# A change to a kernel

A Trainium2 kernel in Tile for eight cores. Each change is traced through the code before it is run; then its result is given, and at the end why.

## The inputs

From the reference program:

~~~python
D_MODEL = 2048
BATCH = 1
SEQ = 256
DEPTH = 1
N_META = 16
HEAD_DIM = 128
FOX_HEADS = 8
SB_HEADS = 8
FOX_WIDTH = FOX_HEADS * HEAD_DIM
SB_WIDTH = SB_HEADS * HEAD_DIM
D_FF = 5632
Q_BLOCK = 128
RMS_EPS = 1e-6
FFN_RESIDUAL_WEIGHT = 0.5
FORGET_BIAS_INIT = 3.0
IN_SIZES = [FOX_WIDTH, FOX_WIDTH, FOX_WIDTH, FOX_HEADS,
            SB_WIDTH, SB_WIDTH, SB_WIDTH,
            D_MODEL, D_MODEL]
IN_PROJ_WIDTH = sum(IN_SIZES)
IN_SPLIT_POINTS = [int(v) for v in np.cumsum(IN_SIZES)[:-1]]
kernel_name = "hybrid_fox_stickbreak_macaron"
_drawn_inputs = setup_float32
def setup_float32(seed: int = 0) -> dict:
    key = jax.random.key(0)
    ks = jax.random.split(key, 20)
    f32 = jnp.float32
    nrm = lambda k, shape, fan_in: jax.random.normal(k, shape, f32) * (fan_in ** -0.5)
    gain = lambda k, shape: 1.0 + 0.02 * jax.random.normal(k, shape, f32)
    return {
        "x": jax.random.normal(ks[0], (BATCH, SEQ, D_MODEL), f32),
        "meta_tokens": jax.random.normal(ks[1], (N_META, D_MODEL), f32),
        "ffn1_norm": gain(ks[2], (DEPTH, D_MODEL)),
        "ffn1_w_gate": nrm(ks[3], (DEPTH, D_MODEL, D_FF), D_MODEL),
        "ffn1_w_up": nrm(ks[4], (DEPTH, D_MODEL, D_FF), D_MODEL),
        "ffn1_w_down": nrm(ks[5], (DEPTH, D_FF, D_MODEL), D_FF),
        "mix_norm": gain(ks[6], (DEPTH, D_MODEL)),
        "w_in": nrm(ks[7], (DEPTH, D_MODEL, IN_PROJ_WIDTH), D_MODEL),
        "b_forget": FORGET_BIAS_INIT + 0.1 * jax.random.normal(ks[8], (DEPTH, FOX_HEADS), f32),
        "fox_q_norm": gain(ks[9], (DEPTH, FOX_HEADS, HEAD_DIM)),
        "fox_k_norm": gain(ks[10], (DEPTH, FOX_HEADS, HEAD_DIM)),
        "w_branch_fox": nrm(ks[11], (DEPTH, FOX_WIDTH, D_MODEL), FOX_WIDTH),
        "w_branch_sb": nrm(ks[12], (DEPTH, SB_WIDTH, D_MODEL), SB_WIDTH),
        "w_out": nrm(ks[13], (DEPTH, D_MODEL, D_MODEL), D_MODEL),
        "ffn2_norm": gain(ks[14], (DEPTH, D_MODEL)),
        "ffn2_w_gate": nrm(ks[15], (DEPTH, D_MODEL, D_FF), D_MODEL),
        "ffn2_w_up": nrm(ks[16], (DEPTH, D_MODEL, D_FF), D_MODEL),
        "ffn2_w_down": nrm(ks[17], (DEPTH, D_FF, D_MODEL), D_FF),
    }
def setup_float32(seed=0):
    import zlib
    import numpy as np
    out = dict(_drawn_inputs(seed))
    spreads = {}
    factors = {'ffn1_norm': 6.221,
     'mix_norm': 5.869,
     'b_forget': 19.374,
     'fox_q_norm': 8.0,
     'fox_k_norm': 8.0,
     'ffn2_norm': 7.493}
    for name, (base, spread) in spreads.items():
        noise = np.random.default_rng([zlib.crc32(name.encode()), seed]).standard_normal(out[name].shape)
        drawn = base * np.exp(spread * noise) if base else spread * noise
        out[name] = __import__('jax').numpy.asarray(drawn.astype(out[name].dtype))
    for name, factor in factors.items():
        out[name] = (out[name] * factor).astype(out[name].dtype)
    return out
def setup_inputs():
    return {k: jnp.asarray(v).astype(jnp.bfloat16) for k, v in setup_float32(0).items()}
~~~

## The kernel

This version passes the check below. Lines that stand in the diff are not repeated here, as marked.

~~~python
import concourse.bass as bass
import concourse.tile as tile
from concourse import mybir
BF = mybir.dt.bfloat16
F32 = mybir.dt.float32
I32 = mybir.dt.int32
ACT = mybir.ActivationFunctionType
OP = mybir.AluOpType
AX = mybir.AxisListType
ALL = ("core_a", "core_b", "hbm")
EPS = 1e-6
L = 272
NEG = -1.0e30
SCALE = 128 ** -0.5
def input_shard_spec():
    d2 = (None, None, ALL)
    d1 = (None, ALL)
    return {
        "ffn1_w_gate": d2, "ffn1_w_up": d2, "ffn1_w_down": d2,
        "ffn2_w_gate": d2, "ffn2_w_up": d2, "ffn2_w_down": d2,
        "w_branch_fox": d2, "w_branch_sb": d2, "w_out": d2,
        "mix_norm": d1, "ffn2_norm": d1, "b_forget": d1,
        "fox_q_norm": (None, ALL, None), "fox_k_norm": (None, ALL, None),
    }
def kernel(tc, ins, outs):
    nc = tc.nc
    pid = nc.sync.partition_id()
    pida = nc.scalar.partition_id()
    with tc.sbuf_pool(name="sb", bufs=1) as sp, tc.psum_pool(name="ps", bufs=8) as pp:
        shared = {}
        def sh(name, shape):
            shared[name] = sp.tile(shape, BF, name=name)
            return shared[name]
        ha = sh("ha", [128, 8, 2 * L])
        hb = sh("hb", [128, 8, 2 * L])
        hc = sh("hc", [128, 8, L])
        hd = sh("hd", [128, 4, L])
        hA = sh("hA", [128, 8, L])
        hB = sh("hB", [128, 8, L])
        oA = sh("oA", [128, 8, 256])
        oB = sh("oB", [128, 8, 256])
        xg = sh("xg", [128, 16, L])
        pr1 = sp.tile([128, 8, 3], F32, name="pr1")
        pr2 = sp.tile([128, 8, 2], F32, name="pr2")
        aps = [t[:] for t in shared.values()] + [pr1[:], pr2[:]]
        with tc.collective(replica_groups=[list(range(8))], shared_outs=aps, sems=24) as cc:
            with tc.manual_schedule():
                body(tc, nc, ins, outs, sp, pp, cc, pid, pida, shared, pr1, pr2)
def body(tc, nc, ins, outs, sp, pp, cc, pid, pida, S, pr1, pr2):
    V, A, P, G = nc.vector, nc.scalar, nc.tensor, nc.gpsimd
    ha, hb, hc, hd, hA, hB, oA, oB, xg = (S[n] for n in ("ha", "hb", "hc", "hd", "hA", "hB", "oA", "oB", "xg"))
    sems = list(cc.sems)
    def t(shape, dt, name, tag=None, bufs=None):
        kw = {}
        if tag:
            kw["tag"] = tag
        if bufs:
            kw["bufs"] = bufs
        return sp.tile(shape, dt, name=name, **kw)
    cnt = [0]
    def bank(dt=F32):
        cnt[0] += 1
        return pp.tile([128, 512 if dt == F32 else 1024], dt, name=f"pb{cnt[0]}", tag="bank")
    loads = []
    def load(dst, src, depth=4):
        i = nc.sync.dma_start(out=dst, in_=src)
        if len(loads) >= depth:
            tc.add_manual_dep(i.ins, loads[-depth].ins.name,
                              mybir.DependencyInfo(mybir.DependencyClass.Sync, mybir.DependencyReason.DATA),
                              reason="bound the loads in flight")
        loads.append(i)
        return i
    def bcast(dst, src, pat, sizes=None):
        s = sems.pop(0)
        kw = {"sizes": sizes} if sizes else {}
        inc = cc.remote_dma_broadcast_einops(dst, src, remote_sem=s, repeat=pat, **kw)
        return lambda: cc.wait_inc(s, inc, acquire=[dst])
    x = ins["x"]
    xv = x[0, :, :].rearrange("(t p) f -> p t f", p=128)
    xt = t([128, 2, 2048], BF, "xt", "x8")
# ... lines 81 to 89 stand in the diff
    onesb = t([128, 128], BF, "onesb")
    mfox = t([128, 128], F32, "mfox")
    msb = t([128, 128], BF, "msb")
    for idt in (ident, identf):
        G.memset(idt[:], 0.0)
        G.affine_select(out=idt[:], in_=idt[:], compare_op=OP.not_equal, fill=1.0, base=0, pattern=[[-1, 128]], channel_multiplier=1)
    V.memset(onesf[:], 1.0)
    V.memset(onesb[:], 1.0)
    G.memset(mfox[:], 0.0)
# ... lines 99 to 120 stand in the diff
        for w in w2:
            G.tensor_copy(w[:, :, 448:512], w[:, :, 896:960])
    def down_load(p):
        w = ins[f"{p}_w_down"][0, :, :].rearrange("(r q) n -> q r n", q=704)
        wr = ins[f"{p}_w_down"][0, :, :].rearrange("(r q) n -> r q n", q=704)
# ... lines 126 to 151 stand in the diff
    pmv = pm[:, 0:288].rearrange("p (k c) -> p k c", c=18)
# ... lines 153 to 159 stand in the diff
                P.transpose(px[:, k * 256 + tt * 128:k * 256 + tt * 128 + 128], xt[:, tt, (q * 4 + k) * 128:(q * 4 + k + 1) * 128], ident[:])
        for k in range(4):
            kk = q * 4 + k
            if k % 2 == 0:
# ... lines 164 to 175 stand in the diff
        t1 = t([128, n], F32, name + "t1", "nrt1%d" % n)
        if pre is not None:
            V.tensor_scalar(xe[:], src, pre, EPS, op0=OP.mult, op1=OP.add)
            src = xe[:]
        V.tensor_scalar(ti[:], src.bitcast(I32), 1, None, op0=OP.logical_shift_right)
        V.tensor_scalar(dst.bitcast(I32), ti[:], -1.0, float(0x5F3759DF), op0=OP.mult, op1=OP.add)
        for _ in range(3):
            V.tensor_tensor(t1[:], dst, dst, op=OP.mult)
# ... lines 184 to 241 stand in the diff
            for j in range(2):
                for r in range(8):
                    out.append((base + j, r, h[:, r, j * n:(j + 1) * n]))
        for r in range(8):
            out.append((4, r, hc[:, r, 0:n]))
# ... lines 247 to 258 stand in the diff
    V.tensor_scalar(gq[:, 0:2], sm[:, 0:2], 0.5, None, op0=OP.mult)
    V.tensor_tensor(gq[:, 2:3], sm[:, 4:5], sm[:, 5:6], op=OP.mult)
    V.tensor_scalar(gq[:, 3:4], sm[:, 6:7], -1.0, None, op0=OP.mult)
    pr = bank(BF)
    for m in range(2):
        P.transpose(pr[:, m * 272:m * 272 + 16], xmo[:, m * 128:(m + 1) * 128], ident[0:16, 0:16])
        for tt in range(2):
            P.transpose(pr[:, m * 272 + 16 + tt * 128:m * 272 + 144 + tt * 128], xo[:, tt, m * 128:(m + 1) * 128], ident[:])
    xres = t([128, 2, L], F32, "xres", "xres")
    xresg = t([128, 2, L], F32, "xresg", "hg")
    for m in range(2):
# ... lines 270 to 471 stand in the diff
        pb = [bank(), bank()]
        o = (oA, oB)[i]
        for s in range(2):
            for m in range(2):
                for r in range(8):
                    P.matmul(pb[s][:, m * 128:(m + 1) * 128], lhsT=wbr[s][:, r, m * 128:(m + 1) * 128], rhs=o[:, r, s * 128:(s + 1) * 128], start=r == 0, stop=r == 7)
        ms_ = t([128, 2, 128], BF, f"ms{i}", f"snd{i}")
        ta = t([128, 2, 128], F32, f"ta{i}", "inc0")
        tb = t([128, 2, 128], F32, f"tb{i}", "inc1")
        V.tensor_tensor(ta[:], pb[0][:, 0:256].rearrange("p (a b) -> p a b", a=2), sig[0][:, :, i * 128:(i + 1) * 128], op=OP.mult)
        V.tensor_tensor(tb[:], pb[1][:, 0:256].rearrange("p (a b) -> p a b", a=2), sig[1][:, :, i * 128:(i + 1) * 128], op=OP.mult)
        V.tensor_tensor(ms_[:], ta[:], tb[:], op=OP.add)
        waits.append(bcast(mg[i].rearrange("p r (a b) -> p r a b", a=2), ms_[:], "R p a b -> S p R a b"))
    for w in waits:
        w()
    pair_up(w2b)
    h2res = t([128, 2, 256], F32, "h2res", "tgt")
    xgf = xg[:].rearrange("p a b -> p (a b)")
    h2 = [xgf[:, i * 2048:(i + 1) * 2048].rearrange("p (r j f) -> p r j f", r=8, j=2) for i in range(2)]
    h2both = xgf[:, 0:4096].rearrange("p (h r j f) -> p r j h f", h=2, r=8, j=2)
    sqh2 = t([128, 2, 256], BF, "sqh2", "sqh")
    waits = []
    for i in range(2):
        po = bank()
        for m in range(2):
            for kk in range(16):
                r, j = kk // 2, kk % 2
                P.matmul(po[:, m * 128:(m + 1) * 128], lhsT=wo[:, kk, m * 128:(m + 1) * 128], rhs=mg[i][:, r, j * 128:(j + 1) * 128], start=kk == 0, stop=kk == 15)
        h2s = t([128, 2, 128], BF, f"h2s{i}", f"snd{i}")
        c0 = 16 + i * 128
        for m in range(2):
            V.scalar_tensor_tensor(h2s[:, m, :], po[:, m * 128:(m + 1) * 128], sm[:, 2 + m:3 + m], h1g[:, m, c0:c0 + 128], op0=OP.mult, op1=OP.add)
        waits.append(bcast(h2[i], h2s[:], "R p j f -> S p R j f"))
        V.tensor_tensor(h2res[:, :, i * 128:(i + 1) * 128], po[:, 0:256].rearrange("p (a b) -> p a b", a=2), h1res[:, :, c0:c0 + 128], op=OP.add)
        A.activation(sqh2[:, :, i * 128:(i + 1) * 128], h2res[:, :, i * 128:(i + 1) * 128], ACT.Square)
    pq = bank()
    for i in range(2):
        for m in range(2):
            P.matmul(pq[:, i:i + 1], lhsT=sqh2[:, m, i * 128:(i + 1) * 128], rhs=onesb[:, 0:1], start=m == 0, stop=m == 1)
    sown2 = t([128, 2], F32, "sown2")
    V.tensor_copy(sown2[:], pq[:, 0:2])
# ... lines 513 to 527 stand in the diff
        for m in range(2):
            P.transpose(pr_[:, m * 128:(m + 1) * 128], h2res[:, m, i * 128:(i + 1) * 128], identf[:])
        A.copy(res[:, i, :], pr_[:, 0:256])
    HT = hid_tiles(256)
    out = outs[0]
    for i in range(2):
        pd = bank()
        for q, (wt, r, ap) in enumerate(HT):
            P.matmul(pd[:, 0:256], lhsT=ap[:, i * 128:(i + 1) * 128], rhs=wd2[wt][:, r, :], start=q == 0, stop=q == 43)
        fo = t([128, 256], BF, f"fo{i}", f"snd{i}")
        V.scalar_tensor_tensor(fo[:], pd[:, 0:256], 0.5, res[:, i, :], op0=OP.mult, op1=OP.add)
        fin = (oA, oB)[i]
        bcast(fin[:], fo[:], "R p f -> S p R f")()
        nc.sync.dma_start(out=out[0, i * 128:(i + 1) * 128, :].rearrange("p (r f) -> p r f", r=8), in_=fin[:])
~~~

## The check

Each version is built for the chip and then run in the instruction-level simulator with its race detector on. The run must end, and the outputs must be finite and agree with the reference within bounds. A version can fail by a data race, a semaphore race, a deadlock, NaN or inf, wrong values, a read of memory that it has not written, or a refusal by the build. The simulator fills memory that was never written with NaN and refuses most reads of bytes that still belong to an earlier tile. Tile gives a tile its slot at its first write; tiles of one tag take their slots in the order in which the code first writes them, while other ready work may be reordered; a deadlock over slots is found when the kernel is built.

## Change 1, to the kernel above

~~~diff
--- before.py
+++ after.py
@@ -81,9 +81,14 @@
     xm = t([32, 2048], BF, "xm", "w4")
     nc.sync.dma_start(out=xm[0:16, :], in_=ins["meta_tokens"][:, :])
     nc.scalar.dma_start(out=xm[16:17, :], in_=ins["ffn1_norm"][:, :])
+    w1 = []
     for c in range(4):
-        e = nc.sync if c % 2 == 0 else nc.scalar
-        e.dma_start(out=xt[:, :, c * 512:(c + 1) * 512], in_=xv[:, :, c * 512:(c + 1) * 512])
+        (nc.sync if c else nc.scalar).dma_start(out=xt[:, :, c * 512:(c + 1) * 512], in_=xv[:, :, c * 512:(c + 1) * 512])
+        w = t([128, 4, 2, 256], BF, f"ffn1w1{c}", f"w1{c}")
+        for s, nm in enumerate(("ffn1_w_gate", "ffn1_w_up")):
+            nc.sync.dma_start(out=w[:, :, s, :], in_=ins[nm][0, c * 512:(c + 1) * 512, 0:256].rearrange("(k p) n -> p k n", p=128))
+        w1.append([w[:, k, :, :] for k in range(4)])
+    w1 = [k for c in w1 for k in c]
     ident = t([128, 128], BF, "ident")
     identf = t([128, 128], F32, "identf")
     onesf = t([128, 128], F32, "onesf")
@@ -99,22 +104,24 @@
     G.affine_select(out=mfox[:], in_=mfox[:], compare_op=OP.is_ge, fill=NEG, base=0, pattern=[[-1, 128]], channel_multiplier=1)
     G.memset(msb[:], 0.0)
     G.affine_select(out=msb[:], in_=msb[:], compare_op=OP.is_gt, fill=NEG, base=0, pattern=[[-1, 128]], channel_multiplier=1)
-    def gu1_load(p, tag):
-        wg, wu = ins[f"{p}_w_gate"], ins[f"{p}_w_up"]
+    def gu1_load(p):
         w1 = []
-        for c in range(4):
-            w = t([128, 4, 2, 256], BF, f"{p}w1{c}", f"{tag}{c}")
-            for s, src in enumerate((wg, wu)):
-                load(w[:, :, s, :], src[0, c * 512:(c + 1) * 512, 0:256].rearrange("(k p) n -> p k n", p=128))
-            w1.append(w)
+        for c in range(2):
+            w = t([128, 8, 2, 256], BF, f"{p}w1{c}", f"wqk{c}")
+            for h in range(2):
+                for s, nm in enumerate((f"{p}_w_gate", f"{p}_w_up")):
+                    r0 = c * 1024 + h * 512
+                    load(w[:, 4 * h:4 * h + 4, s, :], ins[nm][0, r0:r0 + 512, 0:256].rearrange("(k p) n -> p k n", p=128))
+            w1 += [w[:, k, :, :] for k in range(8)]
         return w1
     def gu2_load(p):
-        wg, wu = ins[f"{p}_w_gate"], ins[f"{p}_w_up"]
         w2 = []
         for c in range(4):
             w = t([128, 4, 960], BF, f"{p}w2{c}", f"w2{c}")
-            for s, src in enumerate((wg, wu)):
-                load(w[:, :, s * 512:s * 512 + 448], src[0, c * 512:(c + 1) * 512, 256:704].rearrange("(k p) n -> p k n", p=128))
+            for h in range(2):
+                for s, nm in enumerate((f"{p}_w_gate", f"{p}_w_up")):
+                    r0 = c * 512 + h * 256
+                    load(w[:, 2 * h:2 * h + 2, s * 512:s * 512 + 448], ins[nm][0, r0:r0 + 256, 256:704].rearrange("(k p) n -> p k n", p=128))
             w2.append(w)
         return w2
     def pair_up(w2):
@@ -126,26 +133,16 @@
         tiles = []
         for j in range(5):
             d = t([128, 8, 256], BF, f"{p}wd{j}", f"wd{j}")
-            load(d[:], w[j * 128:(j + 1) * 128, :, :])
+            for h in range(2):
+                load(d[:, 4 * h:4 * h + 4, :], w[j * 128:(j + 1) * 128, 4 * h:4 * h + 4, :])
             tiles.append(d)
         d = t([128, 4, 256], BF, f"{p}wdr", "wdr")
         for r in range(8):
-            load(d[r * 16:(r + 1) * 16, :, :], wr[r, 640:704, :].rearrange("(c p) n -> p c n", p=16), depth=8)
+            G.dma_start(out=d[r * 16:(r + 1) * 16, :, :], in_=wr[r, 640:704, :].rearrange("(c p) n -> p c n", p=16))
         tiles.append(d)
         return tiles
-    w1 = gu1_load("ffn1", "w1")
     w2 = gu2_load("ffn1")
     pair_up(w2)
-    xo = t([128, 2, 256], BF, "xo")
-    xmo = t([16, 256], BF, "xmo")
-    A.dma_start(out=xo[:], in_=xv[:, :, bass.ds(pida * 256, 256)])
-    A.dma_start(out=xmo[:], in_=ins["meta_tokens"][:, bass.ds(pida * 256, 256)])
-    small = t([128, 8], BF, "small")
-    A.dma_start(out=small[:, 0:2], in_=ins["mix_norm"][:, :].rearrange("a (m p) -> (a p) m", p=128))
-    A.dma_start(out=small[:, 2:4], in_=ins["ffn2_norm"][:, :].rearrange("a (m p) -> (a p) m", p=128))
-    A.dma_start(out=small[:, 4:5], in_=ins["fox_q_norm"][0, :, :].rearrange("a p -> p a"))
-    A.dma_start(out=small[:, 5:6], in_=ins["fox_k_norm"][0, :, :].rearrange("a p -> p a"))
-    A.dma_start(out=small[:, 6:7], in_=ins["b_forget"][:, :].broadcast_to([128, 1]))
     pm = bank(BF)
     for k in range(16):
         P.transpose(pm[:, 18 * k:18 * k + 17], xm[0:17, k * 128:(k + 1) * 128], ident[0:17, 0:17])
@@ -153,7 +150,9 @@
     g1 = t([128, 16], F32, "g1")
     V.tensor_copy(g1[:], pmv[:, :, 16])
     V.tensor_tensor(xg[:, :, 0:16], pmv[:, :, 0:16], g1[:].rearrange("p (k a) -> p k a", a=1).broadcast_to([128, 16, 16]), op=OP.mult)
-    for q in range(4):
+    S1c = t([128, 2, 4], F32, "S1c")
+    junk = oA[:].rearrange("p r f -> p (r f)")
+    def xpose(q):
         px = bank(BF)
         for k in range(4):
             for tt in range(2):
@@ -164,12 +163,9 @@
                 V.tensor_scalar(xg[:, kk, 16:L], px[:, k * 256:k * 256 + 256], g1[:, kk:kk + 1], None, op0=OP.mult)
             else:
                 A.activation(xg[:, kk, 16:L], px[:, k * 256:k * 256 + 256], ACT.Copy, scale=g1[:, kk:kk + 1])
-    S1 = t([128, 4], F32, "S1")
-    V.memset(S1[:], 1.0)
-    junk = oA[:].rearrange("p r f -> p (r f)")
-    for tt in range(2):
-        A.activation(junk, xt[:, tt, :], ACT.Square, accum_out=S1[:, tt:tt + 1])
-    A.activation(junk[0:16, :], xm[0:16, :], ACT.Square, accum_out=S1[0:16, 2:3])
+    def xsquare(q):
+        for tt in range(2):
+            A.activation(junk[:, 0:512], xt[:, tt, q * 512:(q + 1) * 512], ACT.Square, accum_out=S1c[:, tt, q:q + 1])
     def rsqrt(dst, src, n, name, pre=None):
         xe = t([128, n], F32, name + "xe", "nrxe%d" % n)
         ti = t([128, n], I32, name + "ti", "nrti%d" % n)
@@ -184,58 +180,67 @@
             V.scalar_tensor_tensor(t1[:], t1[:], -0.5, src, op0=OP.mult, op1=OP.mult)
             V.scalar_tensor_tensor(dst, t1[:], 1.5, dst, op0=OP.add, op1=OP.mult)
         return src
-    def spread(r, cols, name, width):
-        ps = bank()
+    def diags(r, cols, name):
+        out = []
         for i, (c, off, n) in enumerate(cols):
             d = t([128, 128], F32, f"{name}d{i}", f"diag{i}")
             V.tensor_scalar(d[:, 0:n], identf[:, 0:n], r[:, c:c + 1], None, op0=OP.mult)
-            P.matmul(ps[:, off:off + n], lhsT=onesf[:], rhs=d[:, 0:n], start=True, stop=True)
+            out.append((d, off, n))
+        return out
+    def spread(ds, name, width, places=None):
+        ps = None if places else bank()
         rb = t([128, width], F32, name, "rb", bufs=2)
-        A.copy(rb[:], ps[:, 0:width])
+        for i, (d, off, n) in enumerate(ds):
+            dst = places[i][:, 0:n] if places else ps[:, off:off + n]
+            P.matmul(dst, lhsT=onesf[:], rhs=d[:, 0:n], start=True, stop=True)
+            if places:
+                A.copy(rb[:, off:off + n], dst)
+        if not places:
+            A.copy(rb[:], ps[:, 0:width])
         return rb
     own = [t([128, 2, L], BF, "own0"), t([128, 2, L], BF, "own1"), t([128, L], BF, "own2"), t([64, L], BF, "own3")]
     def glu(dst, pg, pu, rbg, rbu, np_, n, name):
         tg = t([128, L], F32, name + "tg", "tg", bufs=2)
-        sg = t([128, L], BF, name + "sg", "sg", bufs=2)
-        vu = t([128, L], BF, name + "vu", "vu", bufs=2)
+        vu = t([128, L], F32, name + "vu", "vu", bufs=2)
         V.tensor_tensor(tg[0:np_, 0:n], pg, rbg, op=OP.mult)
-        A.activation(sg[0:np_, 0:n], tg[0:np_, 0:n], ACT.Silu)
+        A.activation(tg[0:np_, 0:n], tg[0:np_, 0:n], ACT.Silu)
         V.tensor_tensor(vu[0:np_, 0:n], pu, rbu, op=OP.mult)
-        V.tensor_tensor(dst, sg[0:np_, 0:n], vu[0:np_, 0:n], op=OP.mult)
-    def ffn_gu(p, w1, w2, rhs1, rhs2, n, get_rb):
-        waits = []
+        V.tensor_tensor(dst, tg[0:np_, 0:n], vu[0:np_, 0:n], op=OP.mult)
+    def ffn_gu(p, w1, w2, pass1, rhs, n, get_rb):
         b1 = [bank() for _ in range(4)]
-        for off, wd, rf in rhs1:
-            for k in range(16):
-                for j in range(2):
-                    for s in range(2):
-                        P.matmul(b1[2 * j + s][:, off:off + wd], lhsT=w1[k // 4][:, k % 4, s, j * 128:(j + 1) * 128], rhs=rf(k), start=k == 0, stop=k == 15)
-        rb = get_rb()
-        for j in range(2):
-            glu(own[0][:, j, 0:n], b1[2 * j][:, 0:n], b1[2 * j + 1][:, 0:n], rb[:, 0:n], rb[:, 0:n], 128, n, f"{p}a{j}")
+        def step1(k, off, wd, ap):
+            for j in range(2):
+                for s in range(2):
+                    P.matmul(b1[2 * j + s][:, off:off + wd], lhsT=w1[k][:, s, j * 128:(j + 1) * 128], rhs=ap, start=k == 0, stop=k == 15)
+        pass1(step1)
         b2 = [bank() for _ in range(4)]
+        rb = None
         for k in range(16):
             for j in range(2):
                 for s in range(2):
-                    for off, wd, ap in rhs2(k):
-                        P.matmul(b2[2 * j + s][:, off:off + wd], lhsT=w2[k // 4][:, k % 4, s * 512 + j * 128:s * 512 + (j + 1) * 128], rhs=ap, start=k == 0, stop=k == 15)
-        ov = own[0][:, :, 0:n]
-        waits.append(bcast(ha[:, :, 0:2 * n].rearrange("p r (j f) -> p r j f", j=2), ov, "R p j f -> S p R j f"))
+                    P.matmul(b2[2 * j + s][:, 0:n], lhsT=w2[k // 4][:, k % 4, s * 512 + j * 128:s * 512 + (j + 1) * 128], rhs=rhs(k), start=k == 0, stop=k == 15)
+            if k == 5:
+                rb = get_rb([b[:, 272:512] for b in b1])
+                for j in range(2):
+                    glu(own[0][:, j, 0:n], b1[2 * j][:, 0:n], b1[2 * j + 1][:, 0:n], rb[:, 0:n], rb[:, 0:n], 128, n, f"{p}a{j}")
+        w_a = bcast(ha[:, :, 0:2 * n].rearrange("p r (j f) -> p r j f", j=2), own[0][:, :, 0:n], "R p j f -> S p R j f")
         for j in range(2):
             glu(own[1][:, j, 0:n], b2[2 * j][:, 0:n], b2[2 * j + 1][:, 0:n], rb[:, 0:n], rb[:, 0:n], 128, n, f"{p}b{j}")
+        w_b = bcast(hb[:, :, 0:2 * n].rearrange("p r (j f) -> p r j f", j=2), own[1][:, :, 0:n], "R p j f -> S p R j f")
+        w_a()
         b3 = [bank() for _ in range(3)]
         for k in range(16):
-            w = w2[k // 4][:, k % 4, :]
-            for i, lt in enumerate((w[:, 256:384], w[:, 768:896], w[:, 384:512])):
-                for off, wd, ap in rhs2(k):
-                    P.matmul(b3[i][:, off:off + wd], lhsT=lt, rhs=ap, start=k == 0, stop=k == 15)
-        waits.append(bcast(hb[:, :, 0:2 * n].rearrange("p r (j f) -> p r j f", j=2), own[1][:, :, 0:n], "R p j f -> S p R j f"))
+            P.matmul(b3[2][:, 0:n], lhsT=w2[k // 4][:, k % 4, 384:512], rhs=rhs(k), start=k == 0, stop=k == 15)
+        glu(own[3][:, 0:n], b3[2][0:64, 0:n], b3[2][64:128, 0:n], rb[0:64, 0:n], rb[64:128, 0:n], 64, n, f"{p}d")
+        w_d = bcast(hd[:, :, 0:n], own[3][:, 0:n], "R (c p) f -> S (R p) c f", {"p": 16})
+        for i in range(2):
+            for k in range(16):
+                P.matmul(b3[i][:, 0:n], lhsT=w2[k // 4][:, k % 4, 256 + 512 * i:384 + 512 * i], rhs=rhs(k), start=k == 0, stop=k == 15)
+        w_b()
         glu(own[2][:, 0:n], b3[0][:, 0:n], b3[1][:, 0:n], rb[:, 0:n], rb[:, 0:n], 128, n, f"{p}c")
-        waits.append(bcast(hc[:, :, 0:n], own[2][:, 0:n], "R p f -> S p R f"))
-        glu(own[3][:, 0:n], b3[2][0:64, 0:n], b3[2][64:128, 0:n], rb[0:64, 0:n], rb[64:128, 0:n], 64, n, f"{p}d")
-        waits.append(bcast(hd[:, :, 0:n], own[3][:, 0:n], "R (c p) f -> S (R p) c f", {"p": 16}))
-        for w in waits:
-            w()
+        w_c = bcast(hc[:, :, 0:n], own[2][:, 0:n], "R p f -> S p R f")
+        w_d()
+        w_c()
     def hid_tiles(n):
         out = []
         for h, base in ((ha, 0), (hb, 2)):
@@ -247,12 +252,37 @@
         for c in range(4):
             out.append((5, c, hd[:, c, 0:n]))
         return out
-    def rb1f():
-        r1 = t([128, 4], F32, "r1")
+    S1 = t([128, 4], F32, "S1")
+    V.memset(S1[:], 1.0)
+    r1 = t([128, 4], F32, "r1")
+    d1 = []
+    def ffn1_pass1(step):
+        xpose(0)
+        xpose(1)
+        xsquare(0)
+        for q in range(4):
+            for k in range(4):
+                step(q * 4 + k, 0, L, xg[:, q * 4 + k, :])
+            if q < 2:
+                xpose(q + 2)
+                xsquare(q + 1)
+        xsquare(3)
+        A.activation(oB[0:16, :, :].rearrange("p r f -> p (r f)"), xm[0:16, :], ACT.Square, accum_out=S1[0:16, 2:3])
+        V.tensor_reduce(S1[:, 0:2], S1c[:], axis=AX.X, op=OP.add)
         rsqrt(r1[:, 0:3], S1[:, 0:3], 3, "n1", pre=1.0 / 2048)
-        return spread(r1, [(0, 16, 128), (1, 144, 128), (2, 0, 16)], "rb1", L)
+        d1.extend(diags(r1, [(0, 16, 128), (1, 144, 128), (2, 0, 16)], "rb1"))
     wd1 = down_load("ffn1")
-    ffn_gu("ffn1", w1, w2, [(0, L, lambda k: xg[:, k, :])], lambda k: [(0, L, xg[:, k, :])], L, rb1f)
+    xo = t([128, 2, 256], BF, "xo")
+    xmo = t([16, 256], BF, "xmo")
+    nc.sync.dma_start(out=xo[:], in_=xv[:, :, bass.ds(pid * 256, 256)])
+    nc.sync.dma_start(out=xmo[:], in_=ins["meta_tokens"][:, bass.ds(pid * 256, 256)])
+    small = t([128, 8], BF, "small")
+    nc.sync.dma_start(out=small[:, 0:2], in_=ins["mix_norm"][:, :].rearrange("a (m p) -> (a p) m", p=128))
+    nc.sync.dma_start(out=small[:, 2:4], in_=ins["ffn2_norm"][:, :].rearrange("a (m p) -> (a p) m", p=128))
+    nc.sync.dma_start(out=small[:, 4:5], in_=ins["fox_q_norm"][0, :, :].rearrange("a p -> p a"))
+    nc.sync.dma_start(out=small[:, 5:6], in_=ins["fox_k_norm"][0, :, :].rearrange("a p -> p a"))
+    nc.sync.dma_start(out=small[:, 6:7], in_=ins["b_forget"][:, :].broadcast_to([128, 1]))
+    ffn_gu("ffn1", w1, w2, ffn1_pass1, lambda k: xg[:, k, :], L, lambda pl: spread(d1, "rb1", L, pl))
     sm = t([128, 8], F32, "sm")
     V.tensor_copy(sm[:, 0:7], small[:, 0:7])
     gq = t([128, 4], F32, "gq")
@@ -270,202 +300,244 @@
         A.copy(xres[:, m, :], pr[:, m * 272:(m + 1) * 272])
         A.activation(xresg[:, m, :], pr[:, m * 272:(m + 1) * 272], ACT.Copy, scale=sm[:, m:m + 1])
     wi = ins["w_in"][0, :, :].rearrange("(r m p) n -> p m r n", m=2, p=128)
-    wqk = [[t([128, 4, 6, 128], BF, f"wqk{m}{h}", f"wqk{2 * m + h}") for h in range(2)] for m in range(2)]
+    wqk = [t([128, 8, 6, 128], BF, f"wqk{m}", f"wqk{m}") for m in range(2)]
     wgt = [[t([128, 8, 256], BF, f"wgt{m}{i}", f"w1{2 * m + i}") for i in range(2)] for m in range(2)]
     wf = t([128, 2, 8, 1], BF, "wf")
     offs = (0, 1024, 3080, 4104, 2048, 5128)
     for m in range(2):
-        for h in range(2):
-            for i, o in enumerate(offs):
-                load(wqk[m][h][:, :, i, :], wi[:, m, 4 * h:4 * h + 4, bass.ds(pid * 128 + o, 128)])
+        for i, o in enumerate(offs):
+            load(wqk[m][:, :, i, :], wi[:, m, :, bass.ds(pid * 128 + o, 128)])
         load(wf[:, m, :, :], wi[:, m, :, bass.ds(pid + 3072, 1)])
-    for m in range(2):
-        for i, o in enumerate((6152, 8200)):
-            load(wgt[m][i][:], wi[:, m, :, bass.ds(pid * 256 + o, 256)])
+    for i, o in enumerate((6152, 8200)):
+        for m in range(2):
+            for h in range(2):
+                load(wgt[m][i][:, 4 * h:4 * h + 4, :], wi[:, m, 4 * h:4 * h + 4, bass.ds(pid * 256 + o, 256)])
     wbr = [t([128, 8, 256], BF, f"wbr{i}", ("w4", "w4b")[i]) for i in range(2)]
     for i, nm in enumerate(("w_branch_fox", "w_branch_sb")):
-        load(wbr[i][:], ins[nm][0, :, :].rearrange("(r p) n -> p r n", p=128))
+        v = ins[nm][0, :, :].rearrange("(r p) n -> p r n", p=128)
+        for h in range(2):
+            load(wbr[i][:, 4 * h:4 * h + 4, :], v[:, 4 * h:4 * h + 4, :])
     wo = t([128, 16, 256], BF, "wo", "x8")
-    load(wo[:], ins["w_out"][0, :, :].rearrange("(k p) n -> p k n", p=128))
+    for h in range(4):
+        load(wo[:, 4 * h:4 * h + 4, :], ins["w_out"][0, h * 512:(h + 1) * 512, :].rearrange("(k p) n -> p k n", p=128))
+    w1b = gu1_load("ffn2")
     w2b = gu2_load("ffn2")
-    w1b = gu1_load("ffn2", "wqk")
-    wd2 = down_load("ffn2")
     hs = t([128, 2, L], BF, "hs")
     h1res = t([128, 2, L], F32, "h1res")
     sqh = t([128, 2, L], BF, "sqh", "sqh")
     HT = hid_tiles(L)
-    waits = []
+    w_h = []
     for m in range(2):
         pd = bank()
         for i, (wt, r, ap) in enumerate(HT):
             P.matmul(pd[:, 0:L], lhsT=wd1[wt][:, r, m * 128:(m + 1) * 128], rhs=ap, start=i == 0, stop=i == 43)
         V.scalar_tensor_tensor(hs[:, m, :], pd[:, 0:L], gq[:, m:m + 1], xresg[:, m, :], op0=OP.mult, op1=OP.add)
-        waits.append(bcast((hA, hB)[m][:], hs[:, m, :], "R p f -> S p R f"))
+        w_h.append(bcast((hA, hB)[m][:], hs[:, m, :], "R p f -> S p R f"))
         V.scalar_tensor_tensor(h1res[:, m, :], pd[:, 0:L], 0.5, xres[:, m, :], op0=OP.mult, op1=OP.add)
         A.activation(sqh[:, m, :], h1res[:, m, :], ACT.Square)
+        if m == 1:
+            w_h[0]()
     kt = [(0, 128), (128, 128), (256, 16)]
+    QT = [(16, 144), (144, 272)]
+    wff = t([128, 2, 8], F32, "wff")
+    V.tensor_copy(wff[:], wf[:, :, :, 0])
+    h1g = t([128, 2, L], F32, "h1g", "hg")
+    bq = [bank() for _ in range(6)]
     pq = bank()
     sown = t([128, 4], F32, "sown")
     V.memset(sown[:], 256.0)
-    for i, (o, n) in enumerate(kt):
-        for m in range(2):
-            P.matmul(pq[0:n, i:i + 1], lhsT=sqh[:, m, o:o + n], rhs=onesb[:, 0:1], start=m == 0, stop=m == 1)
-    V.tensor_copy(sown[:, 0:2], pq[:, 0:2])
-    V.tensor_copy(sown[0:16, 2:3], pq[0:16, 2:3])
-    waits.append(bcast(pr1[:], sown[:, 0:3], "R p f -> S p R f"))
-    for w in waits:
-        w()
-    h1g = t([128, 2, L], F32, "h1g", "hg")
+    facc = t([128, L], F32, "facc", "facc")
+    ftmp = t([128, L], F32, "ftmp", "inc0")
+    def facc_add(m, r):
+        h = (hA, hB)[m]
+        if m == 0 and r == 0:
+            G.tensor_scalar(facc[:], h[:, r, :], wff[:, m, r:r + 1], None, op0=OP.mult)
+        else:
+            G.tensor_scalar(ftmp[:], h[:, r, :], wff[:, m, r:r + 1], None, op0=OP.mult)
+            G.tensor_tensor(facc[:], facc[:], ftmp[:], op=OP.add)
+    def cmm(m, r, i):
+        P.matmul(bq[i][:, 0:L], lhsT=wqk[m][:, r, i, :], rhs=(hA, hB)[m][:, r, :], start=m == 0 and r == 0, stop=m == 1 and r == 7)
+    for r in range(8):
+        for i in range(6):
+            cmm(0, r, i)
+        if r == 2:
+            for i, (o, n) in enumerate(kt):
+                for m in range(2):
+                    P.matmul(pq[0:n, i:i + 1], lhsT=sqh[:, m, o:o + n], rhs=onesb[:, 0:1], start=m == 0, stop=m == 1)
+            V.tensor_copy(sown[:, 0:2], pq[:, 0:2])
+            V.tensor_copy(sown[0:16, 2:3], pq[0:16, 2:3])
+            w_s = bcast(pr1[:], sown[:, 0:3], "R p f -> S p R f")
+            w_h[1]()
+            w_s()
+    shA = t([128, 128], F32, "shA")
+    shB = t([128, 128], F32, "shB")
+    for sh_, base in ((shA, -16), (shB, 112)):
+        G.memset(sh_[:], 0.0)
+        G.affine_select(out=sh_[:], in_=sh_[:], compare_op=OP.not_equal, fill=1.0, base=base, pattern=[[-1, 128]], channel_multiplier=1)
+    for m in range(2):
+        for r in range(8):
+            facc_add(m, r)
     for m in range(2):
         G.tensor_scalar(h1g[:, m, :], h1res[:, m, :], sm[:, 2 + m:3 + m], None, op0=OP.mult)
-    wff = t([128, 2, 8], F32, "wff")
-    V.tensor_copy(wff[:], wf[:, :, :, 0])
-    bq = [bank() for _ in range(6)]
-    facc = t([128, L], F32, "facc", "facc")
-    for m, h in enumerate((hA, hB)):
-        for r in range(8):
-            for i in range(6):
-                P.matmul(bq[i][:, 0:L], lhsT=wqk[m][r // 4][:, r % 4, i, :], rhs=h[:, r, :], start=m == 0 and r == 0, stop=m == 1 and r == 7)
-            if m == 0 and r == 0:
-                V.tensor_scalar(facc[:], h[:, r, :], wff[:, m, r:r + 1], None, op0=OP.mult)
-            else:
-                V.scalar_tensor_tensor(facc[:], h[:, r, :], wff[:, m, r:r + 1], facc[:], op0=OP.mult, op1=OP.add)
-        if m == 0:
-            ssum = t([128, 4], F32, "ssum")
-            V.tensor_reduce(ssum[:, 0:3], pr1[:].rearrange("p r c -> p c r"), axis=AX.X, op=OP.add)
-            ms2 = t([128, 4], F32, "ms2")
-            r2 = t([128, 4], F32, "r2")
-            V.tensor_scalar(ms2[:, 0:3], ssum[:, 0:3], 1.0 / 2048, EPS, op0=OP.mult, op1=OP.add)
-            rsqrt(r2[:, 0:3], ms2[:, 0:3], 3, "n2")
-    rb2 = spread(r2, [(0, 0, 128), (1, 128, 128), (2, 256, 16)], "rb2", L)
+    ssum = t([128, 4], F32, "ssum")
+    ms2 = t([128, 4], F32, "ms2")
+    r2 = t([128, 4], F32, "r2")
+    V.tensor_reduce(ssum[:, 0:3], pr1[:].rearrange("p r c -> p c r"), axis=AX.X, op=OP.add)
+    V.tensor_scalar(ms2[:, 0:3], ssum[:, 0:3], 1.0 / 2048, EPS, op0=OP.mult, op1=OP.add)
+    rsqrt(r2[:, 0:3], ms2[:, 0:3], 3, "n2")
+    d2 = diags(r2, [(0, 0, 128), (1, 128, 128), (2, 256, 16)], "rb2")
     sqq = t([128, 2, L], BF, "sqq", "sqh")
     qf = t([128, L], BF, "qf")
     kf = t([128, L], BF, "kf")
     qs = t([128, L], BF, "qs")
     ks = t([128, L], BF, "ks")
     vT = [t([128, L], BF, f"vT{i}") for i in range(2)]
-    A.activation(sqq[:, 0, :], bq[0][:, 0:L], ACT.Square)
-    A.activation(sqq[:, 1, :], bq[1][:, 0:L], ACT.Square)
-    V.scalar_tensor_tensor(qs[:], bq[2][:, 0:L], SCALE, rb2[:], op0=OP.mult, op1=OP.mult)
-    V.tensor_tensor(ks[:], bq[3][:, 0:L], rb2[:], op=OP.mult)
-    A.activation(qf[:], bq[0][:, 0:L], ACT.Copy, scale=gq[:, 2:3])
-    pf = bank()
-    P.matmul(pf[:, 0:1], lhsT=sqq[:, 0, 16:144], rhs=onesb[:, 0:1], start=True, stop=True)
-    P.matmul(pf[:, 1:2], lhsT=sqq[:, 0, 144:272], rhs=onesb[:, 0:1], start=True, stop=True)
-    for i, (o, n) in enumerate(kt):
-        P.matmul(pf[0:n, 2 + i:3 + i], lhsT=sqq[:, 1, o:o + n], rhs=onesb[:, 0:1], start=True, stop=True)
-    pff = bank()
-    P.matmul(pff[:, 0:L], lhsT=onesf[:], rhs=facc[:], start=True, stop=True)
-    pe = bank()
+    mse = t([128, 8], F32, "mse")
     sff = t([128, 8], F32, "sff")
     ff = t([128, 8], F32, "ff")
+    for r in range(8):
+        cmm(1, r, 0)
+    A.activation(sqq[:, 0, :], bq[0][:, 0:L], ACT.Square)
+    for r in range(8):
+        cmm(1, r, 1)
+    A.activation(sqq[:, 1, :], bq[1][:, 0:L], ACT.Square)
+    rb2 = spread(d2, "rb2", L)
+    A.activation(qf[:], bq[0][:, 0:L], ACT.Copy, scale=gq[:, 2:3])
+    P.matmul(pq[:, 8:9], lhsT=shA[:], rhs=ms2[:, 0:1], start=True, stop=False)
+    P.matmul(pq[:, 8:9], lhsT=shB[:], rhs=ms2[:, 1:2], start=False, stop=True)
+    P.matmul(pq[:, 9:10], lhsT=shA[:], rhs=ms2[:, 1:2], start=True, stop=False)
+    P.matmul(pq[:, 9:10], lhsT=shB[:], rhs=ms2[:, 2:3], start=False, stop=True)
     V.memset(sff[:], 1.0)
-    shA = t([128, 128], F32, "shA")
-    shB = t([128, 128], F32, "shB")
-    for sh_, base in ((shA, -16), (shB, 112)):
-        G.memset(sh_[:], 0.0)
-        G.affine_select(out=sh_[:], in_=sh_[:], compare_op=OP.not_equal, fill=1.0, base=base, pattern=[[-1, 128]], channel_multiplier=1)
-    V.memset(ms2[16:128, 2:3] if False else ms2[:, 3:4], 0.0)
-    P.matmul(pe[:, 0:1], lhsT=shA[:], rhs=ms2[:, 0:1], start=True, stop=False)
-    P.matmul(pe[:, 0:1], lhsT=shB[:], rhs=ms2[:, 1:2], start=False, stop=True)
-    P.matmul(pe[:, 1:2], lhsT=shA[:], rhs=ms2[:, 1:2], start=True, stop=False)
-    P.matmul(pe[:, 1:2], lhsT=shB[:], rhs=ms2[:, 2:3], start=False, stop=True)
-    mse = t([128, 8], F32, "mse")
-    V.tensor_copy(mse[:, 0:2], pe[:, 0:2])
-    V.tensor_copy(mse[:, 2:5], ms2[:, 0:3])
-    V.tensor_scalar(mse[:, 0:5], mse[:, 0:5], EPS, None, op0=OP.mult)
-    V.scalar_tensor_tensor(sff[:, 0:4], pf[:, 0:4], 1.0 / 128, mse[:, 0:4], op0=OP.mult, op1=OP.add)
-    V.scalar_tensor_tensor(sff[0:16, 4:5], pf[0:16, 4:5], 1.0 / 128, mse[0:16, 4:5], op0=OP.mult, op1=OP.add)
+    V.tensor_scalar(mse[:, 0:2], pq[:, 8:10], EPS, None, op0=OP.mult)
+    V.tensor_scalar(mse[:, 2:5], ms2[:, 0:3], EPS, None, op0=OP.mult)
+    for r in range(8):
+        cmm(1, r, 2)
+    P.matmul(pq[:, 16:17], lhsT=sqq[:, 0, 16:144], rhs=onesb[:, 0:1], start=True, stop=True)
+    P.matmul(pq[:, 17:18], lhsT=sqq[:, 0, 144:272], rhs=onesb[:, 0:1], start=True, stop=True)
+    for i, (o, n) in enumerate(kt):
+        P.matmul(pq[0:n, 18 + i:19 + i], lhsT=sqq[:, 1, o:o + n], rhs=onesb[:, 0:1], start=True, stop=True)
+    V.scalar_tensor_tensor(qs[:], bq[2][:, 0:L], SCALE, rb2[:], op0=OP.mult, op1=OP.mult)
+    for r in range(8):
+        cmm(1, r, 3)
+    V.scalar_tensor_tensor(sff[:, 0:4], pq[:, 16:20], 1.0 / 128, mse[:, 0:4], op0=OP.mult, op1=OP.add)
+    V.scalar_tensor_tensor(sff[0:16, 4:5], pq[0:16, 20:21], 1.0 / 128, mse[0:16, 4:5], op0=OP.mult, op1=OP.add)
     rsqrt(ff[:, 0:5], sff[:, 0:5], 5, "n3")
+    d3 = diags(ff, [(2, 0, 128), (3, 128, 128), (4, 256, 16)], "fkb")
+    V.tensor_tensor(ks[:], bq[3][:, 0:L], rb2[:], op=OP.mult)
     V.tensor_scalar(ff[:, 0:2], ff[:, 0:2], SCALE, None, op0=OP.mult)
-    fkb = spread(ff, [(2, 0, 128), (3, 128, 128), (4, 256, 16)], "fkb", L)
-    V.tensor_tensor(kf[:], bq[1][:, 0:L], fkb[:], op=OP.mult)
-    V.tensor_tensor(vT[0][:], bq[4][:, 0:L], rb2[:], op=OP.mult)
-    V.tensor_tensor(vT[1][:], bq[5][:, 0:L], rb2[:], op=OP.mult)
-    fl = t([128, L], F32, "fl", "facc")
-    V.tensor_tensor(fl[:], pff[:, 0:L], rb2[:], op=OP.mult)
+    for r in range(8):
+        cmm(1, r, 4)
+    P.matmul(pq[:, 128:128 + L], lhsT=onesf[:], rhs=facc[:], start=True, stop=True)
+    fl = t([128, L], F32, "fl", "vu", bufs=2)
+    V.tensor_tensor(fl[:], pq[:, 128:128 + L], rb2[:], op=OP.mult)
     spf = t([128, L], F32, "spf", "spz0")
     A.activation(spf[:], fl[:], ACT.Softplus, scale=-1.0, bias=gq[:, 3:4])
     D = t([128, L], F32, "D")
     V.tensor_tensor_scan(D[:], spf[:], spf[:], 0.0, op0=OP.add, op1=OP.bypass)
     Dm = [t([128, L], F32, f"Dm{i}") for i in range(2)]
-    QT = [(16, 144), (144, 272)]
     for i, (o, nk) in enumerate(QT):
+        G.tensor_tensor(Dm[i][:, o:o + 128], D[:, o:o + 128], mfox[:], op=OP.add)
         G.tensor_copy(Dm[i][:, 0:o], D[:, 0:o])
-        G.tensor_tensor(Dm[i][:, o:o + 128], D[:, o:o + 128], mfox[:], op=OP.add)
+    fkb = spread(d3, "fkb", L)
+    V.tensor_tensor(kf[:], bq[1][:, 0:L], fkb[:], op=OP.mult)
+    for r in range(8):
+        cmm(1, r, 5)
+    pz, pl = bank(), bank()
+    zo = (0, 144)
+    for i, (o, nk) in enumerate(QT):
+        c = zo[i]
+        P.matmul(pz[:, c:c + nk], lhsT=qs[:, o:o + 128], rhs=ks[:, 0:nk], start=True, stop=False)
+        P.matmul(pz[:, c + o:c + o + 128], lhsT=ident[:], rhs=msb[:], start=False, stop=True)
+    for i, (o, nk) in enumerate(QT):
+        P.matmul(pl[:, zo[i]:zo[i] + nk], lhsT=qf[:, o:o + 128], rhs=kf[:, 0:nk], start=True, stop=True)
+    spz = []
+    for i, (o, nk) in enumerate(QT):
+        s = t([128, L], F32, f"spz{i}", f"spz{i}")
+        A.activation(s[:, 0:nk], pz[:, zo[i]:zo[i] + nk], ACT.Softplus)
+        spz.append(s)
+    Vt = [t([128, 3, 128], BF, f"V{i}") for i in range(2)]
+    V.tensor_tensor(vT[0][:], bq[4][:, 0:L], rb2[:], op=OP.mult)
     sig = [t([128, 2, 256], BF, f"sig{i}") for i in range(2)]
-    for i in range(2):
-        pg = bank()
-        for m2 in range(2):
-            for kk in range(16):
-                m, r = kk // 8, kk % 8
-                P.matmul(pg[:, m2 * 256:(m2 + 1) * 256], lhsT=wgt[m][i][:, r, m2 * 128:(m2 + 1) * 128], rhs=(hA, hB)[m][:, r, 16:L], start=kk == 0, stop=kk == 15)
+    def gate_mm(i, m2, pg):
+        for kk in range(16):
+            m, r = kk // 8, kk % 8
+            P.matmul(pg[:, m2 * 256:(m2 + 1) * 256], lhsT=wgt[m][i][:, r, m2 * 128:(m2 + 1) * 128], rhs=(hA, hB)[m][:, r, 16:L], start=kk == 0, stop=kk == 15)
+    def gate_out(i, pg):
         tgt = t([128, 2, 256], F32, f"tgt{i}", "tgt")
         for m2 in range(2):
             V.tensor_tensor(tgt[:, m2, :], pg[:, m2 * 256:(m2 + 1) * 256], rb2[:, 16:L], op=OP.mult)
         A.activation(sig[i][:], tgt[:], ACT.Tanh, scale=0.5)
         G.tensor_scalar(sig[i][:], sig[i][:], 0.5, 0.5, op0=OP.mult, op1=OP.add)
-    pz = []
-    for i, (o, nk) in enumerate(QT):
-        b = bank()
-        P.matmul(b[:, 0:nk], lhsT=qs[:, o:o + 128], rhs=ks[:, 0:nk], start=True, stop=False)
-        P.matmul(b[:, o:o + 128], lhsT=ident[:], rhs=msb[:], start=False, stop=True)
-        pz.append(b)
-    pl = []
-    for i, (o, nk) in enumerate(QT):
-        b = bank()
-        P.matmul(b[:, 0:nk], lhsT=qf[:, o:o + 128], rhs=kf[:, 0:nk], start=True, stop=True)
-        pl.append(b)
-    Vt = [t([128, 3, 128], BF, f"V{i}") for i in range(2)]
-    for i in range(2):
+    def fox(i):
+        o, nk = QT[i]
+        T = t([128, L], F32, f"T{i}", "tg", bufs=2)
+        V.scalar_tensor_tensor(T[:, 0:nk], pl[:, zo[i]:zo[i] + nk], ff[:, i:i + 1], Dm[i][:, 0:nk], op0=OP.mult, op1=OP.add)
+        mx = t([128, 1], F32, f"mx{i}")
+        V.tensor_reduce(mx[:], T[:, 0:nk], axis=AX.X, op=OP.max, negate=True)
+        e = t([128, L], BF, f"e{i}", f"e{i}")
+        sm_ = t([128, 1], F32, f"sme{i}")
+        A.activation(e[:, 0:nk], T[:, 0:nk], ACT.Exp, bias=mx[:, 0:1], accum_out=sm_[:])
+        return e, sm_
+    def sb(i):
+        o, nk = QT[i]
+        inc = t([128, L], F32, f"inc{i}", f"inc{i}")
+        V.tensor_tensor_scan(inc[:, 0:nk][:, ::-1], spz[i][:, 0:nk][:, ::-1], spz[i][:, 0:nk][:, ::-1], 0.0, op0=OP.add, op1=OP.bypass)
+        V.tensor_tensor(inc[:, 0:nk], pz[:, zo[i]:zo[i] + nk], inc[:, 0:nk], op=OP.subtract)
+        w = t([128, L], BF, f"w{i}", f"w{i}")
+        A.activation(w[:, 0:nk], inc[:, 0:nk], ACT.Exp)
+        return w
+    def fnorm(i, e, sm_):
+        nk = QT[i][1]
+        rs = t([128, 1], F32, f"rs{i}")
+        V.reciprocal(rs[:], sm_[:])
+        pn = t([128, L], BF, f"pn{i}", f"pn{i}")
+        V.tensor_scalar(pn[:, 0:nk], e[:, 0:nk], rs[:, 0:1], None, op0=OP.mult)
+        return pn
+    def vtrans(i):
         pv = bank(BF)
         for j, (o, n) in enumerate(kt):
             P.transpose(pv[0:n, j * 128:(j + 1) * 128], vT[i][:, o:o + n], ident[:])
         A.copy(Vt[i][:, 0:2, :], pv[:, 0:256].rearrange("p (a b) -> p a b", a=2))
         A.copy(Vt[i][0:16, 2, :], pv[0:16, 256:384])
-    spz = []
-    for i, (o, nk) in enumerate(QT):
-        s = t([128, L], F32, f"spz{i}", f"spz{i}")
-        A.activation(s[:, 0:nk], pz[i][:, 0:nk], ACT.Softplus)
-        spz.append(s)
-    PW = [[None, None], [None, None]]
-    for i, (o, nk) in enumerate(QT):
-        T = t([128, L], F32, f"T{i}", "tg", bufs=2)
-        V.scalar_tensor_tensor(T[:, 0:nk], pl[i][:, 0:nk], ff[:, i:i + 1], Dm[i][:, 0:nk], op0=OP.mult, op1=OP.add)
-        mx = t([128, 1], F32, f"mx{i}")
-        V.tensor_reduce(mx[:], T[:, 0:nk], axis=AX.X, op=OP.max, negate=True)
-        e = t([128, L], BF, f"e{i}", f"e{i}")
-        sm_ = t([128, 1], F32, f"sme{i}")
-        A.activation(e[:, 0:nk], T[:, 0:nk], ACT.Exp, bias=mx[:, 0:1], accum_out=sm_[:])
-        inc = t([128, L], F32, f"inc{i}", f"inc{i}")
-        V.tensor_tensor_scan(inc[:, 0:nk][:, ::-1], spz[i][:, 0:nk][:, ::-1], spz[i][:, 0:nk][:, ::-1], 0.0, op0=OP.add, op1=OP.bypass)
-        V.tensor_tensor(inc[:, 0:nk], pz[i][:, 0:nk], inc[:, 0:nk], op=OP.subtract)
-        w = t([128, L], BF, f"w{i}", f"w{i}")
-        A.activation(w[:, 0:nk], inc[:, 0:nk], ACT.Exp)
-        rs = t([128, 1], F32, f"rs{i}")
-        V.reciprocal(rs[:], sm_[:])
-        pn = t([128, L], BF, f"pn{i}", f"pn{i}")
-        V.tensor_scalar(pn[:, 0:nk], e[:, 0:nk], rs[:, 0:1], None, op0=OP.mult)
-        PW[i] = [pn, w]
-    osend = []
-    waits = []
-    for i, (o, nk) in enumerate(QT):
-        po = bank()
+    w_o = []
+    def attend(i, ws):
+        o, nk = QT[i]
+        po, pt = bank(), bank(BF)
         os_ = t([128, 2, 128], BF, f"os{i}", f"snd{i}")
         kts = [(a, min(n, nk - a)) for a, n in kt if a < nk]
-        pt = bank(BF)
+        nf = len(kts) - 1
         pT = t([128, 2, 3, 128], BF, f"pT{i}")
-        for hd_ in range(2):
+        for h in (1, 0):
             for j, (a, n) in enumerate(kts):
-                P.transpose(pt[0:n, hd_ * 384 + j * 128:hd_ * 384 + (j + 1) * 128], PW[i][hd_][:, a:a + n], ident[:])
+                P.transpose(pt[0:n, h * 384 + j * 128:h * 384 + (j + 1) * 128], ws[h][:, a:a + n], ident[:])
+            cp = V.tensor_copy if h else A.copy
+            cp(pT[:, h, 0:nf, :], pt[:, h * 384:h * 384 + nf * 128].rearrange("p (a b) -> p a b", a=nf))
+            cp(pT[0:16, h, nf, :], pt[0:16, h * 384 + nf * 128:h * 384 + nf * 128 + 128])
+        for h in (1, 0):
             for j, (a, n) in enumerate(kts):
-                V.tensor_copy(pT[0:n, hd_, j, :], pt[0:n, hd_ * 384 + j * 128:hd_ * 384 + (j + 1) * 128])
-            for j, (a, n) in enumerate(kts):
-                P.matmul(po[:, hd_ * 128:(hd_ + 1) * 128], lhsT=Vt[hd_][0:n, j, :], rhs=pT[0:n, hd_, j, :], start=j == 0, stop=j == len(kts) - 1)
+                P.matmul(po[:, h * 128:(h + 1) * 128], lhsT=Vt[h][0:n, a // 128, :], rhs=pT[0:n, h, j, :], start=j == 0, stop=j == len(kts) - 1)
         A.copy(os_[:], po[:, 0:256].rearrange("p (a b) -> p a b", a=2))
-        waits.append(bcast((oA, oB)[i][:].rearrange("p r (a b) -> p r a b", a=2), os_[:], "R p a b -> S p R a b"))
-    for w in waits:
-        w()
+        w_o.append(bcast((oA, oB)[i][:].rearrange("p r (a b) -> p r a b", a=2), os_[:], "R p a b -> S p R a b"))
+    pgF, pgS = bank(), bank()
+    gate_mm(0, 0, pgF)
+    w0 = sb(0)
+    e0 = fox(0)
+    vtrans(0)
+    V.tensor_tensor(vT[1][:], bq[5][:, 0:L], rb2[:], op=OP.mult)
+    vtrans(1)
+    gate_mm(0, 1, pgF)
+    w1_ = sb(1)
+    p0 = fnorm(0, *e0)
+    e1 = fox(1)
+    attend(0, (p0, w0))
+    gate_mm(1, 0, pgS)
+    p1 = fnorm(1, *e1)
+    attend(1, (p1, w1_))
+    w_o[0]()
+    w_o[1]()
+    gate_out(0, pgF)
+    gate_mm(1, 1, pgS)
+    gate_out(1, pgS)
     mg = [hA[:, :, 0:256], hB[:, :, 0:256]]
     waits = []
     for i in range(2):
@@ -513,15 +585,18 @@
     waits.append(bcast(pr2[:], sown2[:], "R p f -> S p R f"))
     for w in waits:
         w()
-    def rb3f():
+    wd2 = down_load("ffn2")
+    def ffn2_pass1(step):
+        for i in range(2):
+            for k in range(16):
+                step(k, i * 128, 128, h2[i][:, k // 2, k % 2, :])
         s3 = t([128, 2], F32, "s3")
         V.tensor_reduce(s3[:], pr2[:].rearrange("p r c -> p c r"), axis=AX.X, op=OP.add)
         r3 = t([128, 2], F32, "r3")
         rsqrt(r3[:], s3[:], 2, "n4", pre=1.0 / 2048)
-        return spread(r3, [(0, 0, 128), (1, 128, 128)], "rb3", 256)
-    hk = lambda i, k: h2[i][:, k // 2, k % 2, :]
-    ffn_gu("ffn2", w1b, w2b, [(0, 128, lambda k: hk(0, k)), (128, 128, lambda k: hk(1, k))],
-           lambda k: [(0, 256, h2both[:, k // 2, k % 2, :, :])], 256, rb3f)
+        d4.extend(diags(r3, [(0, 0, 128), (1, 128, 128)], "rb3"))
+    d4 = []
+    ffn_gu("ffn2", w1b, w2b, ffn2_pass1, lambda k: h2both[:, k // 2, k % 2, :, :], 256, lambda pl: spread(d4, "rb3", 256, pl))
     res = t([128, 2, 256], F32, "res", "xres")
     for i in range(2):
         pr_ = bank()
~~~

### Trace

1. Hunks in order.
 - (a) `w1` loads go inline on sync, tags `w10`..`w13`, and `xt` chunk 0 goes on scalar.
 - (b) `gu1_load` uses two tiles on tags `wqk0/1`, and `gu2_load` splits each load in two.
 - (c) `down_load` halves each load, and `wdr` goes on gpsimd. `xo`, `xmo` and `small` move to sync with `pid`.
 - (d) `xpose`, `xsquare`, `S1c`.
 - (e) `spread` splits into `diags` and `spread(places)`. `glu` keeps F32 and drops `sg`.
 - (f) `ffn_gu` is reordered: `rb` is built at k == 5 inside spare columns of `b1`, and waits interleave.
 - (g) `ffn1_pass1`.
 - (h) Mixer: `wqk` becomes two tiles, `w1b` loads before `w2b`, `facc` goes to gpsimd, `pq` is shared, `pz` and `pl` are one bank each, the gate is split into `gate_mm`/`gate_out`, and `attend` is interleaved.
 - (i) `wd2` loads later; `ffn2_pass1`.

2. Tag sizes. `wqk{m}` is 8·6·128·2 = 12288 B, twice; formerly 6144 B four times, so equal. The `w1b` tile is 8·2·256·2 = 8192 B and fits the slot. `wgt` is 4096 B, equal to `w1{c}`. Dropping `sg` (two of 544 B) pays for `vu` in F32 (two times 544 B more). Growth is `S1c` at 32 B plus padding. No space question.

3. Is every byte of `S1c` written before `V.tensor_reduce(S1[:, 0:2], S1c[:], ...)`? `xsquare(0)` runs first; trip q=0 runs `xpose(2)`, `xsquare(1)`; q=1 runs `xpose(3)`, `xsquare(2)`; then `xsquare(3)`. Each writes `S1c[:, tt, q:q+1]` for tt = 0, 1, so all eight columns are filled. `accum_out` into an unwritten tile is also how `sme{i}` works in the old code, without a memset. `step(8..11)` reads `xg` rows written by `xpose(2)`. Closed.

4. New scratch `oB[0:16]`: can a peer's later write into `oB` meet it? The write shares its instruction with `S1[0:16, 2:3]`, which feeds `r1`, `rb`, the glu outputs, `hs` and the `hA` send. A peer sends `oB` only after receiving every core's `hA`. Ordered.

5. PSUM in `ffn_gu`. By first write: `pm`, `px0`, `px1`, `b1` (4), `px2`, `px3`, `b2` (4). While `b2` runs k = 0..5, `b1` holds four banks; `pm` and the `px` tiles have all their readers before that in the code, so `b2` gets the other four from the free slots. At k == 5 the diagonal matmuls write `b1[i][:, 272:272+n]` for i = 0..2 with start=True. The Trainium skill's PSUM page says that such a start clears the bank's written-bits and not its data, and the `b1` groups are already stopped. The glu then reads intact sums in columns 0:272. `b3` adds three banks after `b1` is released: 7 live. No slot cycle.

6. Diagonal tiles `diag0..2`: `d1` is read at k == 5, `d2` is written afterwards; `rb2 = spread(d2, ...)` stands before `d3`; `fkb` stands before `d4`. Good.

7. Shared `pq`. Columns 0..2, 8..9, 16..20 and 128..399 are used in turn. The accumulating pairs, such as `pq[:, 8:9]` start then continue, have no other start in that bank between them. Column 20 is read only on 0:16, where it is written. `pz`: columns 0:144 finish both matmuls before the second start at 144:416, and 416 ≤ 512. Sound.

8. Banks in the mixer: `bq` 6 + `pq` + one `spread` bank = 8, with `pd` and `pr` already read. At `pz` and `pl`, `bq[0..3]` and `pq` have had their readers. Attend has at most `pgF`, `pgS` and both pairs `po`, `pt`, with `pz` and `pl` read before it in the code. No deadlock here.

9. Gpsimd `facc`: operands `hA`/`hB`, `wff`, `facc`, `ftmp` are all SBUF. `ftmp` shares `inc0`, first written before `inc0`'s own tile. `facc` feeds `fl`, `D`, `Dm`, `T` and thus the `oA` send. Legal.

10. Sync queue: `w1b` loads wait for the last `cmm(1, r, 5)`, and `w2b` queues behind. The old code already issued `w1b` before the broadcasts in program order, with the same wait on the mixer matmuls; the later consumers `pair_up(w2b)` and ffn2 come after those matmuls. Broadcast count: 4+2+1+2+2+2+1+4+2 = 20 of 24 semaphores.

11. `attend`: for i=0, nk=144, `kts` = (0,128), (128,16), nf=1; for i=1 nf=2 plus a tail of 16. `Vt[h][0:n, a // 128, :]` gives 0, 1, 2. The V and A copies of `pt` read one bank; the tracker for a shared tensor serializes them. Correct.

12. Now the receive buffers. `mg = [hA[:, :, 0:256], hB[:, :, 0:256]]` are overwritten by every peer's broadcast of `ms_`. Who last reads `hA`/`hB` on a core? `gate_mm` does: `rhs=(hA, hB)[m][:, r, 16:L]`, 16 matmuls per call. Formerly all four gate groups stood on PE before the `po` matmuls, so a core's `oA`/`oB` sends followed its last gate read. Now the order is `attend(1, (p1, w1_))`, `w_o[0]()`, `w_o[1]()`, `gate_out(0, pgF)`, `gate_mm(1, 1, pgS)`.

13. Does anything still order core Y's `gate_mm(1, 1)` before core X's `mg` write into Y? X needs Y's `oB`, which Y sends after `A.copy(os_[:], po...)`, dependent on `attend(1)` only. Y's 16 matmuls of `gate_mm(1, 1)` follow `attend(1)` in PE order, so that send does not imply them. X also needs its own `gate_out(1)`, hence its own `gate_mm(1, 1)`, but that says nothing of Y's. Between `oB` and `mg` no further message goes from Y to X.

14. Example: Y is delayed at kk = 3, reading `hA[:, 3, 16:272]`. X has all of `oA` and `oB`, completes its gate and branch matmuls, and sends `ms0` into Y's `hA[:, X, 0:256]`. Columns 16:256 overlap the ones read at kk = X. For i=1 the same holds for `hB` at kk = 8+X. A semaphore carried only by `oB` cannot order this pair. The local dependence of X's broadcast covers X's own reads alone. The architecture page of the Trainium skill calls unsynchronised concurrent access to one memory a real hazard. No printed line has a peer grant permission to overwrite.

15. Other late reads checked for the same shape: `gate_mm(1, 0)` stands before `attend(1)`, so it precedes the `oB` send; ffn1's `b3[0..1]` reads of `xg` precede the `hc` send, hence the `h2` writes; `ha` reads in the ffn1 down pass precede `hs`. These are ordered.

16. Weighing: slots, PSUM bits, shapes and semaphores hold in the printed lines. The one unordered pair is the PE read of `hA`/`hB` in `gate_mm(1, 1)` against a peer's `mg` write. With roughly equal cores the data may well come out right, but the race detector judges ordering. The forecast is a data race, with the remaining doubt over whether the broadcast carries a ready handshake that is not visible.

Verdict before the run: it fails with a data race (chance of passing: 24 in 100).

### Result

The version failed with a data race.

~~~text
concourse.bass_interp.WorkerRaceCondition: Worker process crashed during simulation: 1 (exit code 1), 2 (exit code 1), 3 (exit code 1), 4 (exit code 1), 5 (exit code 1), 6 (exit code 1), 7 (exit code 1), 8 (exit code 1)
Worker 1 raised bass_rust.RaceCondition: Multi-core race on hA_108: prior op issued by core 0, current op issued by core 2 (detected on core 0)
WRITE(hA_108) without proper synchronization with prior op READ(hA_108) which is core 0 PE instruction #1030, but this WRITE is only synchronized with core 0 PE instructions through #968.
Prior Instruction I-1188 :  PE Matmult out=[dt.float32@pb32_1045_set+256:[[512, 128], [1, 256]]] in=[dt.bfloat16@hA_108_set+560:[[2176, 128], [1, 256]], dt.bfloat16@wgt01_593_set+640:[[2048, 128], [1, 128]]] start_tensor_calc=False stop_tensor_calc=False tile_size=(128, 128) tile_position=(0, 0) ldweights=False  layer=timed_kernel
Current Instruction I-1247 :  PL RemoteDMABroadcastHostgenTriggerAnt wait:S[DVE_88]>=125 out=[dt.bfloat16@hA_108_set:[[2176, 128], [272, 8], [1, 256]]] in=[dt.bfloat16@ms0_1241_set:[[256, 128], [1, 256]]] contiguous_bytes=512 remote_sem=110 remote_sem_name=collective_9_88 local_sem_update=SyncUpdate(sync_type='semaphore', id=147, ant_name='DMAHOSTGEN2_88', update_mode='sem-add-imm', update_value=16, update_reg=None) src_stride_d=0 src_stride_i=262144 src_stride_j=0 dst_stride_s=544 dst_stride_i=262144 dst_stride_j=0 dim_i=128 dim_j=1 dst_shared=False cce=0 cce_dtype=0 replica_group_size=8 port [cut]
Prior Instruction Traceback:
File "kernel.py", line 48, in kernel
body(tc, nc, ins, outs, sp, pp, cc, pid, pida, shared, pr1, pr2)
File "kernel.py", line 539, in body
gate_mm(1, 1, pgS)
File "kernel.py", line 464, in gate_mm
P.matmul(pg[:, m2 * 256:(m2 + 1) * 256], lhsT=wgt[m][i][:, r, m2 * 128:(m2 + 1) * 128], rhs=(hA, hB)[m][:, r, 16:L], start=kk == 0, stop=kk == 15)
~~~

## Trying a fix

The message pairs core 2's `ms0` broadcast into `hA` with core 0's read in `gate_mm(1, 1, pgS)`: offset 560 = 2*272+16, so kk = 2, PE #1030. Steps 12 to 14 name this pair, but `ms0` needs less than they say: for i=0, `o` is `oA` in both passes over `s`, so a peer's `oB` is never required. From the last `po` matmul of `attend(0)` to that read stand 16+12+3 = 31 matmuls or transposes; at two PE instructions each, 62, which gives #968. Hence `gate_mm(1, 0, pgS)` races too, contrary to step 15. The change put both calls behind `attend(0)`. A repair must place all `hA` reads before the `oA` send, which waits for `attend(0)` on PE; moving only behind the `oB` send's condition would not suffice.

~~~diff
--- before.py
+++ after.py
@@ -530,6 +530,7 @@
     p0 = fnorm(0, *e0)
     e1 = fox(1)
+    gate_mm(1, 0, pgS)
+    gate_mm(1, 1, pgS)
     attend(0, (p0, w0))
-    gate_mm(1, 0, pgS)
     p1 = fnorm(1, *e1)
     attend(1, (p1, w1_))
@@ -537,5 +538,4 @@
     w_o[1]()
     gate_out(0, pgF)
-    gate_mm(1, 1, pgS)
     gate_out(1, pgS)
     mg = [hA[:, :, 0:256], hB[:, :, 0:256]]
~~~

All four gate groups now precede `attend(0)` on PE, so each core's `oA` send follows its gate reads, and a peer's `ms0` needs that `oA`. The `facc` reads feed the same send. `pgS` takes its bank earlier; `pz`, `pl`, `pgF`, `pgS` and both pairs `po`, `pt` make at most 8. Later overwrites of `xg`, `ha`, `oA` and `oB` appear ordered by intervening messages. The remaining risk is another fault that the race hid. Chance of passing: 80 in 100.

The patched version passed the check.

The run confirms that the race is gone and that no second fault follows it; it was not run on a chip. The patch cures the fault. It takes back the placing of two gate groups behind `attend(0)` and `attend(1)`, and leaves the rest of the change as it was. "Must place all `hA` reads before the `oA` send" is too strong: a further message sent after those reads, and required by `ms0`, would also order them. Two PE instructions each is likely, not printed.

## Why change 1 failed

The rule comes from the message: a remote write must be ordered after this core's earlier reads of those bytes. Before the change all four gate groups stood on PE ahead of the attention matmuls, so the `oA` send followed them. The change put `gate_mm(1, 0, pgS)` and `gate_mm(1, 1, pgS)` behind `attend(0)`, so the `oA` send no longer waits for them. The lines `w_o[0]()` and `w_o[1]()` hold no engine: `cc.wait_inc` only declares the count, and up to `ms0` only the core's own later accesses of the buffer in `acquire` wait for it. So `w_o[1]()` does not make `ms0`, which reads only `oA`, wait for `oB`.

On a chip the same semaphores are all that orders the cores, and the Trainium skill's architecture page calls unsynchronised access to one memory a real hazard. A core that lags would multiply overwritten `hA` (not run).

The trace in hindsight. The forecast was right. Steps 12 and 13 decided it, naming the matmul group and the write.

False for `ms0`: step 13, "X needs Y's `oB`"; only `ms1` needs it. Step 15 orders `gate_mm(1, 0)` by the `oB` send, which does not protect it from `ms0`. Step 16's "The one unordered pair" is false for the same reason: the `hA` reads of `gate_mm(1, 0)` are a second. Step 10, "`w1b` loads wait for the last `cmm(1, r, 5)`": the first tile, on `wqk0`, waits only for `cmm(0, 7, 5)`.

Step 16's doubt about a ready handshake is settled: the message shows none. The patched version leaves no gate read after the `oA` send.

To carry over. When a read of a buffer that peers will overwrite is moved later, find the last message from the reading core that the peer's write actually depends on, through `acquire` and the operands, directly or by way of another core, and check that the moved read is ordered before that send.
